# Rescheduling the RG-LRU gate, decay and a² work across the scalar, vector and Pool engines in the mixer loop, with matching moves of weight splits and the LRU norm sum

A Trainium2 kernel in raw Bass, reviewed for correctness before it was run.

## The reference

~~~python
import jax, jax.numpy as jnp
from jax import lax
import numpy as np
D_MODEL = 1024
BATCH = 1
SEQ = 512
DEPTH = 1
CHUNK = 64
N_META = 16
HEAD_DIM = 64
N_Q_HEADS = 8
N_KV_HEADS = 2
Q_PER_KV = N_Q_HEADS // N_KV_HEADS
ATTN_WIDTH = N_Q_HEADS * HEAD_DIM
KV_WIDTH = N_KV_HEADS * HEAD_DIM
WINDOW = 128
WINDOW_CHUNKS = WINDOW // CHUNK
LRU_WIDTH = D_MODEL // 2
LRU_BLOCKS = 8
LRU_BLOCK = LRU_WIDTH // LRU_BLOCKS
CONV_WIDTH = 4
LRU_C = 8.0
MIX_WIDTH = ATTN_WIDTH + LRU_WIDTH
IN_WIDTH = ATTN_WIDTH + 2 * KV_WIDTH + 2 * LRU_WIDTH
D_FF = 2816
EPS = 1e-6
ATTN_SCALE = HEAD_DIM ** -0.5
NEG_INF = -1e30
kernel_name = "hymba_rglru_swa_sink_macaron"
def rms_norm(x, g):
    xf = x.astype(jnp.float32)
    y = xf * lax.rsqrt(jnp.mean(xf * xf, axis=-1, keepdims=True) + EPS)
    return (y * g.astype(jnp.float32)).astype(x.dtype)
def swiglu(x, w_gate, w_up, w_down):
    return (jax.nn.silu(x @ w_gate) * (x @ w_up)) @ w_down
def sink_attention(q, k, v, valid, sinks):
    logits = jnp.einsum('bnqhgd,bnkhd->bhgnqk', q, k,
                        preferred_element_type=jnp.float32) * ATTN_SCALE
    logits = jnp.where(valid, logits, NEG_INF)
    s = sinks.astype(jnp.float32)[None, :, :, None, None, None]
    m = jnp.maximum(jnp.max(logits, axis=-1, keepdims=True), s)
    p = jnp.exp(logits - m)
    w = p / (jnp.sum(p, axis=-1, keepdims=True) + jnp.exp(s - m))
    return jnp.einsum('bhgnqk,bnkhd->bnqhgd', w.astype(v.dtype), v)
def windowed_chunk_attention(q, k, v, sinks):
    B, L = q.shape[0], q.shape[1]
    n_chunks = (L - N_META) // CHUNK
    out_meta = sink_attention(q[:, None, :N_META], k[:, None, :N_META], v[:, None, :N_META],
                              jnp.ones((1, 1, N_META), dtype=bool), sinks)
    out_meta = out_meta.reshape(B, N_META, ATTN_WIDTH)
    q_r = q[:, N_META:].reshape(B, n_chunks, CHUNK, N_KV_HEADS, Q_PER_KV, HEAD_DIM)
    k_r = k[:, N_META:].reshape(B, n_chunks, CHUNK, N_KV_HEADS, HEAD_DIM)
    v_r = v[:, N_META:].reshape(B, n_chunks, CHUNK, N_KV_HEADS, HEAD_DIM)
    k_meta = jnp.broadcast_to(k[:, None, :N_META], (B, n_chunks, N_META, N_KV_HEADS, HEAD_DIM))
    v_meta = jnp.broadcast_to(v[:, None, :N_META], (B, n_chunks, N_META, N_KV_HEADS, HEAD_DIM))
    chunk_ids = jnp.arange(n_chunks)[:, None]
    k_parts, v_parts = [k_meta], [v_meta]
    masks = [jnp.ones((n_chunks, N_META), dtype=bool)]
    for d in range(WINDOW_CHUNKS - 1, 0, -1):
        pad = ((0, 0), (d, 0), (0, 0), (0, 0), (0, 0))
        k_parts.append(jnp.pad(k_r[:, :n_chunks - d], pad))
        v_parts.append(jnp.pad(v_r[:, :n_chunks - d], pad))
        masks.append(jnp.broadcast_to(chunk_ids >= d, (n_chunks, CHUNK)))
    k_parts.append(k_r)
    v_parts.append(v_r)
    masks.append(jnp.ones((n_chunks, CHUNK), dtype=bool))
    keys = jnp.concatenate(k_parts, axis=2)
    vals = jnp.concatenate(v_parts, axis=2)
    valid = jnp.concatenate(masks, axis=-1)[:, None, :]
    out_real = sink_attention(q_r, keys, vals, valid, sinks)
    out_real = out_real.reshape(B, n_chunks * CHUNK, ATTN_WIDTH)
    return jnp.concatenate([out_meta, out_real], axis=1)
def causal_depthwise_conv(x, w, b):
    y = lax.conv_general_dilated(x, w[:, None, :].astype(x.dtype), window_strides=(1,),
                                 padding=[(CONV_WIDTH - 1, 0)],
                                 dimension_numbers=('NWC', 'WIO', 'NWC'),
                                 feature_group_count=x.shape[-1])
    return y + b
def rg_lru(x, w_a, b_a, w_x, b_x, lam):
    B, L, C = x.shape
    xb = x.reshape(B, L, LRU_BLOCKS, LRU_BLOCK)
    r = jax.nn.sigmoid(jnp.einsum('blhi,hij->blhj', xb, w_a) + b_a).reshape(B, L, C)
    i = jax.nn.sigmoid(jnp.einsum('blhi,hij->blhj', xb, w_x) + b_x).reshape(B, L, C)
    log_a = -LRU_C * r.astype(jnp.float32) * jax.nn.softplus(-lam.astype(jnp.float32))
    a = jnp.exp(log_a)
    u = jnp.sqrt(-jnp.expm1(2.0 * log_a)) * (i * x).astype(jnp.float32)
    def combine(left, right):
        a1, b1 = left
        a2, b2 = right
        return a1 * a2, a2 * b1 + b2
    _, h = lax.associative_scan(combine, (a, u), axis=1)
    return h.astype(x.dtype)
def hybrid_mixer(h, w_in, sinks, conv_w, conv_b, lru_wa, lru_ba, lru_wx, lru_bx,
                 lru_lambda, attn_out_norm, lru_out_norm, w_out):
    B, L, _ = h.shape
    proj = h @ w_in
    s1 = ATTN_WIDTH
    s2 = s1 + KV_WIDTH
    s3 = s2 + KV_WIDTH
    s4 = s3 + LRU_WIDTH
    q, k, v, x_lru, gate = jnp.split(proj, [s1, s2, s3, s4], axis=-1)
    q = q.reshape(B, L, N_KV_HEADS, Q_PER_KV, HEAD_DIM)
    k = k.reshape(B, L, N_KV_HEADS, HEAD_DIM)
    v = v.reshape(B, L, N_KV_HEADS, HEAD_DIM)
    y_attn = windowed_chunk_attention(q, k, v, sinks.reshape(N_KV_HEADS, Q_PER_KV))
    x_lru = causal_depthwise_conv(x_lru, conv_w, conv_b)
    y_lru = rg_lru(x_lru, lru_wa, lru_ba, lru_wx, lru_bx, lru_lambda) * jax.nn.gelu(gate)
    y = jnp.concatenate([rms_norm(y_attn, attn_out_norm), rms_norm(y_lru, lru_out_norm)], axis=-1)
    return y @ w_out
def setup_inputs(seed: int = 0) -> dict:
    key = jax.random.key(seed)
    ks = jax.random.split(key, 26)
    f32 = jnp.float32
    def nrm(k, shape, scale):
        return jax.random.normal(k, shape, f32) * scale
    def gain(k, shape):
        return 1.0 + 0.05 * jax.random.normal(k, shape, f32)
    a0 = jax.random.uniform(ks[14], (DEPTH, LRU_WIDTH), f32, minval=0.9, maxval=0.999)
    sig = a0 ** (1.0 / LRU_C)
    lru_lambda = jnp.log(sig) - jnp.log1p(-sig)
    return {
        "x": nrm(ks[0], (BATCH, SEQ, D_MODEL), 1.0),
        "meta_tokens": nrm(ks[1], (N_META, D_MODEL), 1.0),
        "ffn1_norm": gain(ks[2], (DEPTH, D_MODEL)),
        "ffn1_w_gate": nrm(ks[3], (DEPTH, D_MODEL, D_FF), D_MODEL ** -0.5),
        "ffn1_w_up": nrm(ks[4], (DEPTH, D_MODEL, D_FF), D_MODEL ** -0.5),
        "ffn1_w_down": nrm(ks[5], (DEPTH, D_FF, D_MODEL), D_FF ** -0.5),
        "mix_norm": gain(ks[6], (DEPTH, D_MODEL)),
        "w_in": nrm(ks[7], (DEPTH, D_MODEL, IN_WIDTH), D_MODEL ** -0.5),
        "attn_sinks": nrm(ks[8], (DEPTH, N_Q_HEADS), 1.0),
        "conv_w": nrm(ks[9], (DEPTH, CONV_WIDTH, LRU_WIDTH), CONV_WIDTH ** -0.5),
        "conv_b": nrm(ks[10], (DEPTH, LRU_WIDTH), 0.02),
        "lru_wa": nrm(ks[11], (DEPTH, LRU_BLOCKS, LRU_BLOCK, LRU_BLOCK), LRU_BLOCK ** -0.5),
        "lru_ba": nrm(ks[12], (DEPTH, LRU_BLOCKS, LRU_BLOCK), 0.02),
        "lru_wx": nrm(ks[13], (DEPTH, LRU_BLOCKS, LRU_BLOCK, LRU_BLOCK), LRU_BLOCK ** -0.5),
        "lru_bx": nrm(ks[15], (DEPTH, LRU_BLOCKS, LRU_BLOCK), 0.02),
        "lru_lambda": lru_lambda,
        "attn_out_norm": gain(ks[16], (DEPTH, ATTN_WIDTH)),
        "lru_out_norm": gain(ks[17], (DEPTH, LRU_WIDTH)),
        "w_out": nrm(ks[18], (DEPTH, MIX_WIDTH, D_MODEL), MIX_WIDTH ** -0.5),
        "ffn2_norm": gain(ks[19], (DEPTH, D_MODEL)),
        "ffn2_w_gate": nrm(ks[20], (DEPTH, D_MODEL, D_FF), D_MODEL ** -0.5),
        "ffn2_w_up": nrm(ks[21], (DEPTH, D_MODEL, D_FF), D_MODEL ** -0.5),
        "ffn2_w_down": nrm(ks[22], (DEPTH, D_FF, D_MODEL), D_FF ** -0.5),
        "final_norm": gain(ks[23], (D_MODEL,)),
    }
def reference(x, meta_tokens, ffn1_norm, ffn1_w_gate, ffn1_w_up, ffn1_w_down, mix_norm,
              w_in, attn_sinks, conv_w, conv_b, lru_wa, lru_ba, lru_wx, lru_bx, lru_lambda,
              attn_out_norm, lru_out_norm, w_out, ffn2_norm, ffn2_w_gate, ffn2_w_up,
              ffn2_w_down, final_norm):
    B = x.shape[0]
    meta = jnp.broadcast_to(meta_tokens[None].astype(x.dtype), (B, N_META, D_MODEL))
    h = jnp.concatenate([meta, x], axis=1)
    for l in range(DEPTH):
        h = h + 0.5 * swiglu(rms_norm(h, ffn1_norm[l]), ffn1_w_gate[l], ffn1_w_up[l], ffn1_w_down[l])
        h = h + hybrid_mixer(rms_norm(h, mix_norm[l]), w_in[l], attn_sinks[l], conv_w[l], conv_b[l],
                             lru_wa[l], lru_ba[l], lru_wx[l], lru_bx[l], lru_lambda[l],
                             attn_out_norm[l], lru_out_norm[l], w_out[l])
        h = h + 0.5 * swiglu(rms_norm(h, ffn2_norm[l]), ffn2_w_gate[l], ffn2_w_up[l], ffn2_w_down[l])
    h = rms_norm(h, final_norm)
    return h[:, N_META:]
_drawn_inputs = setup_inputs
def setup_inputs(seed=0):
    import zlib
    import numpy as np
    out = dict(_drawn_inputs(seed))
    spreads = {}
    factors = {'attn_sinks': 8.0, 'lru_ba': 8.0, 'lru_bx': 8.0, 'ffn2_norm': 3.917}
    for name, (base, spread) in spreads.items():
        noise = np.random.default_rng([zlib.crc32(name.encode()), seed]).standard_normal(out[name].shape)
        drawn = base * np.exp(spread * noise) if base else spread * noise
        out[name] = __import__('jax').numpy.asarray(drawn.astype(out[name].dtype))
    for name, factor in factors.items():
        out[name] = (out[name] * factor).astype(out[name].dtype)
    return out
~~~

## The kernel before

This version passed the check below.

Parts that the change does not touch are left out, as marked.

~~~python
import math
from contextlib import ExitStack
import concourse.bass as bass
from concourse import mybir
F32 = mybir.dt.float32
F32R = mybir.dt.float32r
ALU = mybir.AluOpType
ACT = mybir.ActivationFunctionType
AX_X = mybir.AxisListType.X
P = 128
D_MODEL, SEQ, N_META, D_FF = 1024, 512, 16, 2816
CHUNK, HEAD_DIM, LRU_WIDTH, CONV_WIDTH = 64, 64, 512, 4
EPS, LRU_C = 1e-6, 8.0
ATTN_SCALE = HEAD_DIM ** -0.5
L = N_META + SEQ
KD = D_MODEL // P
J = D_FF // P
HJ = J // 2
NB = LRU_WIDTH // P
NC = SEQ // CHUNK
KEYS = N_META + 2 * CHUNK
ATTN_WIDTH = NB * P
SLOTS, RAW = 4, 2
HALF = KD // 2 * P
U_GU = (0, 82)
U_DOWN = (44, 126)
U_IN, U_OUT = 60, 74
U_Q, U_V, U_X, U_BRANCH = U_IN + 1, U_IN + 1 + NB, U_IN + 2 + NB, U_IN + 2 + 2 * NB
GATES_IN = U_X + 2
TURNS = 2 * J // SLOTS
# ... lines 31 to 39 left out
OUT_PAIRS = (0, 1, 3)
READS_OUT = (_reads[0], _reads[1], TURNS, TURNS)
READS_FFN2 = tuple(READS_OUT[q] + (len(range(OUT_PAIRS.index(q), 2 * NB, 3)) if q in OUT_PAIRS else 0)
                   for q in range(4))
ALL = [(0, 0, L // 2), (1, L // 2, L // 2)]
REAL = [(0, N_META, SEQ)]
POOL_OUT, DVE_OUT = (0, 1), (2, 3, 4, 5, 6, 7)
OUT_ORDER = (2, 3, 4, 5, 0, 6, 7, 1)
TB = SEQ // P
VEC = {}
# ... lines 50 to 54 left out
NVEC = _at
def keys(c):
    return KEYS if c else KEYS - CHUNK
def build_layer(nc, x_t, ffn1_gu, ffn1_down, w_in, w_out, ffn2_gu, ffn2_down, gate_w, vecs, out_t):
    with ExitStack() as ctx:
        def sb(name, shape, dt=F32, where=ctx):
            return where.enter_context(nc.sbuf_tensor(name, shape, dt))
        def sem(name):
            return ctx.enter_context(nc.semaphore(name))
# ... lines 64 to 81 left out
        with ExitStack() as early:
            q_t = sb("q_t", [P, NB, SEQ], F32, early)
            k_win = sb("k_win", [P, NC, KEYS], F32, early)
        ya_head = sb("ya_head", [P, NB, SEQ], F32R)
        ya_tail = sb("ya_tail", [P, NB, SEQ], F32R)
# ... lines 87 to 97 left out
        yl_head = sb("yl_head", [P, NB, SEQ], F32R)
        v_win = sb("v_win", [P, NC, P])
        v_meta = sb("v_meta", [N_META, P])
        prob = sb("prob", [P, NB, KEYS])
        y_attn = sb("y_attn", [P, NB, SEQ])
        x_pad = sb("x_pad", [P, CONV_WIDTH - 1 + L])
        xc = sb("xc", [P, NB, L])
        r_a = sb("r_a", [P, NB, L])
        i_u = sb("i_u", [P, NB, L])
        a_sq = sb("a_sq", [P, L])
        gate_bd = sb("gate_bd", [P, 2, NB, P])
        ident = sb("ident", [P, P])
        small = sb("small", [P, 16, NB])
        rms_tok = {}
        diagonal = prob[:, :, :].rearrange("p b n -> p (b n)")[:, 0:SEQ]
        last_chunk_sq = y_attn[:, 0, :]
        ps = [ctx.enter_context(nc.psum_tensor(f"ps{i}", [P, 2, 512], F32)) for i in range(4)]
        ps_c, ps_d = ps[2], ps[3]
        token_sum = ps_c[:, 0, 0:64 * TB]
        y_scaled = (y_scaled_even[:, :, :], v_win[:, :, :].rearrange("p (a c) d -> p a (c d)", a=2))
        rstd_attn = x_pad[:, 0:SEQ]
        rstd_lru = rstd[:, N_META:L]
        x_landed = [sem(f"x_landed{k}") for k in range(KD)]
        vec_landed, bd_landed = sem("vec_landed"), sem("bd_landed")
        w_landed = [sem(f"w_landed{r}") for r in range(RAW)]
        half_landed, half_head, half_tail = sem("half_landed"), sem("half_head"), sem("half_tail")
        head_made, tail_made = sem("head_made"), sem("tail_made")
        units_done = sem("units_done")
        pair_read = [sem(f"pair_read{q}") for q in range(4)]
        const_made, mixer_const = sem("const_made"), sem("mixer_const")
        h_ready, xg_head_made, xg_tail_made = sem("h_ready"), sem("xg_head_made"), sem("xg_tail_made")
        sum_zero, square_made, sum_made = sem("sum_zero"), sem("square_made"), sem("sum_made")
        norm_summed, rms_made, rstd_made = sem("norm_summed"), sem("rms_made"), sem("rstd_made")
        silu_made, hid_made = sem("silu_made"), sem("hid_made")
        hid_head_made, hid_tail_made = sem("hid_head_made"), sem("hid_tail_made")
        dve_chain = sem("dve_chain")
        pool_chain, act_chain = sem("pool_chain"), sem("act_chain")
        lru_consts, lam_exp = sem("lru_consts"), sem("lam_exp")
        k_windows, v_turned, v_kept = sem("k_windows"), sem("v_turned"), sem("v_kept")
        scores_made, bias_made = sem("scores_made"), sem("bias_made")
        exp_made, prob_made = sem("exp_made"), sem("prob_made")
        p_turned, p_kept, pm_kept = sem("p_turned"), sem("p_kept"), sem("pm_kept")
        pv_made, ya_kept, ya_squared = sem("pv_made"), sem("ya_kept"), sem("ya_squared")
        conv_made, gate_ready, ix_made = sem("conv_made"), sem("gate_ready"), sem("ix_made")
        a_made, om_made, root_made, u_made = sem("a_made"), sem("om_made"), sem("root_made"), sem("u_made")
        gelu_made = sem("gelu_made")
        gates_made = sem("gates_made")
        yl_made, yl_squared, lru_summed = sem("yl_made"), sem("yl_squared"), sem("lru_summed")
        ya_head_made, ya_tail_made = sem("ya_head_made"), sem("ya_tail_made")
        yl_head_made, yl_tail_made = sem("yl_head_made"), sem("yl_tail_made")
        h_attn = sem("h_attn")
        last_square, identity_again, diagonal_made = sem("last_square"), sem("identity_again"), sem("diagonal_made")
        rstd_spread, rstd_kept, gained = sem("rstd_spread"), sem("rstd_kept"), sem("gained")
        out_made, pool_out_made, stored = sem("out_made"), sem("pool_out_made"), sem("stored")
        def unit_tiles(n):
            return HJ if (U_DOWN[0] <= n < U_IN or n >= U_DOWN[1]) else KD
        def col(name, i):
            return vec[:, VEC[name] + i:VEC[name] + i + 1]
        def plus(n, i, per):
            return n if i is None else i * per + n
        def block_of(t, k, i=None, per=0, cols=slice(0, L)):
            if i is None:
                return t[:, k, cols]
# ... lines 161 to 180 left out
        for n, which in enumerate((SUM_ATTN, SUM_LRU, SUM_FINAL)):
            rms_tok[which] = small[:, n, :]
        block = ctx.enter_context(nc.Block())
        @block.sync
# ... lines 185 to 227 left out
        def _(pe):
# ... lines 229 to 316 left out
            def turn_values():
                wait_read(pe, MIX_PLACE[U_V])
                pe.wait_ge(mixer_const, 2)
                for c in range(1, NC):
# ... lines 321 to 373 left out
            for b in range(NB):
                project(U_Q + b, REAL)
            for p in range(NC + 1):
                gates = U_V + p - GATES_IN
                def within(t):
                    if p == 1 and t == 1:
                        turn_values()
                    if p and t == (4 if p == 1 else 2):
                        turn_probs(p - 1)
                    if 0 <= gates < NB and t == 2:
                        lru_gate(gates, 0)
                    if p < NC and t == 3:
                        scores(p)
                    if p and t == (6 if p == 1 else 5):
                        values(p - 1)
                    if 0 <= gates < NB and t == 5:
                        lru_gate(gates, 1)
                project(U_V + p, ALL if U_V + p < U_BRANCH else REAL, within)
            for u in range(2 * NB):
                attn = u < NB
                head, tail = (ya_head, ya_tail) if attn else (yl_head, yl_tail)
                def before(t):
                    if u % NB == 0:
                        pe.wait_ge(ya_head_made if attn else yl_head_made, t % NB + 1)
                        pe.wait_ge(ya_tail_made if attn else yl_tail_made, t % NB + 1)
                    if u == 0 and t == 2:
                        pe.wait_ge(ya_squared, NC)
                        token_sums(sum_sq[:, N_META:L]).then_inc(norm_summed, 1)
                    if u == 1 and t == 4:
                        spread_rstd(0, ps_c[:, 1, :]).then_inc(rstd_spread, 1)
                    if u == 3 and t == 0:
                        pe.wait_ge(lru_summed, 1)
                        token_sums(a_sq[:, 0:SEQ]).then_inc(norm_summed, 1)
                    if u == 3 and t == 6:
                        spread_rstd(1, ps_c[:, 0, :]).then_inc(rstd_spread, 1)
                place = out_place(u)
                wait_read(pe, place, more=0)
                product(U_OUT + u, ps[place[0]], KD, lambda t: (head[:, t % NB, :], tail[:, t % NB, :]),
                        [(0, 0, SEQ)], before=before, group=NB)
            ffn(1, REAL)
            pe.wait_ge(sum_made, 4 * KD - 2)
            token_sums(sum_sq[:, N_META:L], last=False)
            pe.wait_ge(last_square, 1)
            token_sums(last_chunk_sq, first=False).then_inc(norm_summed, 1)
            spread_rstd(2, ps_d[:, 0, :]).then_inc(rstd_spread, 1)
            pe.matmul(ps_d[:, 1, :], ones[:, :], diagonal, start=True, stop=True).then_inc(rstd_spread, 1)
        @block.scalar
        def _(act):
            def split_head(n, i=None):
                cols = unit_tiles(n) * P
                act.wait_ge(w_landed[n % RAW], plus(16 * (n // RAW + 1), i, 16 * SLOTS // RAW))
# ... lines 425 to 429 left out
            def root(which, src, dst, width):
                act.wait_ge(norm_summed, which)
                act.activation(dst, src, ACT.Sqrt, scale=1.0 / width, bias=eps[:, 0:1]).then_inc(rms_made, 1)
            def token_root(which, width):
                root(which, token_sum.rearrange("p (b n) -> p b n", b=TB)[:, :, 0], rms_tok[which], width)
            def ffn(f, pieces):
                cols = span(pieces)
                def four(j, n, i=None):
                    for jj in (j, j + 1):
                        wait_read(act, gu_place(f, 2 * jj), i)
                        act.activation(gate_s[:, cols], gate_s[:, cols], ACT.Silu).then_inc(silu_made, 1)
                        split_head(n + 2 * (jj - j), i)
                        act.wait_ge(hid_made, plus(J * f + jj + 1, i, 2))
                        act.activation(block_of(hid_head, jj, i, 2, cols), up_s[:, cols],
                                       ACT.Copy).then_inc(hid_head_made, 1)
                        split_head(n + 2 * (jj - j) + 1, i)
                root(SUM_FFN1 if f == 0 else SUM_FFN2, banks(ps_c, pieces), by_piece(rstd[:, cols], pieces), D_MODEL)
                with act.Fori(0, TURNS - 1) as i:
                    four(0, U_GU[f] + SLOTS, i)
                four(J - 2, U_DOWN[f])
                def down(m, n, i=None):
                    if n is not None:
                        split_head(n, i)
                    if f == 0:
                        wait_read(act, down_place(f, m), i)
                        gain = vec[:, bass.ds(i * 2 + (VEC["mix"] + m), 1)] if i is not None else col("mix", m)
                        act.activation(block_of(xg_head, m, i, 2), block_of(h, m, i, 2), ACT.Copy,
                                       scale=gain).then_inc(xg_head_made, 1)
                    if n is not None:
                        split_head(n + 1, i)
                with act.Fori(0, 2 * KD // SLOTS - 1) as i:
                    for m in range(2):
# ... lines 462 to 467 left out
            for k in range(KD):
                act.wait_ge(x_landed[k], 16)
                act.activation(xg_head[:, k, :], h[:, k, :], ACT.Copy, scale=col("ffn1", k)).then_inc(xg_head_made, 1)
                if k == 0:
                    act.wait_ge(half_landed, 16)
                    act.activation(w_head[:, 0, 0:HALF], w_raw[:, 0, 0:HALF], ACT.Copy).then_inc(half_head, 1)
                if k == 1:
                    act.wait_ge(w_landed[0], 16)
                    act.activation(w_head[:, 0, HALF:KD * P], w_raw[:, 0, HALF:KD * P], ACT.Copy).then_inc(head_made, 1)
            split_head(1)
            for k in range(KD):
                if k >= 3:
                    act.wait_ge(sum_made, k - 2)
                dst = sum_sq if k == 0 else (gate_s, up_s)[k % 2]
                act.activation(dst[:, :], h[:, k, :], ACT.Square).then_inc(square_made, 1)
                if k == 3:
                    split_head(2)
            split_head(3)
            ffn(0, ALL)
            root(SUM_MIX, banks(ps_c, ALL), by_piece(rstd[:, :], ALL), D_MODEL)
            for u in range(NB + 1):
                split_head(U_IN + SLOTS + u)
                if u == 1:
                    act.wait_ge(lru_consts, 1)
                    act.activation(small[:, 1, :], small[:, 0, :], ACT.Exp, scale=-1.0).then_inc(lam_exp, 1)
            def keep_turned_values():
                act.wait_ge(v_turned, 1)
                act.activation(v_win[:, 1:NC, :].rearrange("p c d -> p (c d)"),
                               ps_d[:, :, :].rearrange("p a n -> p (a n)")[:, P:NC * P], ACT.Copy)
                act.activation(v_meta[:, :], ps_d[0:N_META, 0, 0:P], ACT.Copy).then_inc(v_kept, 1)
            def exps(c):
# ... lines 499 to 503 left out
                for b in range(NB):
                    act.activation(prob[:, b, 0:n], ps_c[:, b // 2, (b % 2) * KEYS:(b % 2) * KEYS + n], ACT.Exp,
                                   scale=ATTN_SCALE, bias=small[:, 8, b:b + 1], accum_out=small[:, 9, b:b + 1])
                act.activation(small[:, 11, :], small[:, 10, :], ACT.Exp).then_inc(exp_made, 1)
            def keep_probs(c):
                n = keys(c) - N_META
                act.wait_ge(p_turned, c + 1)
                if c:
                    act.wait_ge(pv_made, c)
                act.activation(p_t[0:n, :], ps_d[0:n, 0, :], ACT.Copy).then_inc(p_kept, 1)
            def keep_gate(b, g):
                act.wait_ge(gates_made, 2 * b + g + 1)
                q = MIX_PLACE[g, b][0]
                act.activation(by_piece((r_a, i_u)[g][:, b, :], ALL), banks(ps[q], ALL), ACT.Copy).then_inc(pair_read[q], 1)
            def gate_sigmoids(b):
                for g, gate in enumerate((r_a, i_u)):
                    wait_read(act, MIX_PLACE[g, b])
                    act.activation(gate[:, b, :], gate[:, b, :], ACT.Sigmoid, bias=col(("ba", "bx")[g], b)).then_inc(gate_ready, 1)
            def decay(b):
                act.wait_ge(lru_consts, 2)
                act.wait_ge(gate_ready, 2 * b + 1)
                act.activation(one_m_a2[:, b, :], r_a[:, b, :], ACT.Tanh, scale=small[:, 7, b:b + 1])
                act.activation(r_a[:, b, :], r_a[:, b, :], ACT.Exp, scale=small[:, 6, b:b + 1]).then_inc(act_chain, 1)
                act.wait_ge(act_chain, b + 1)
                if b:
                    act.wait_ge(om_made, b)
                act.activation(a_sq[:, :], r_a[:, b, :], ACT.Square).then_inc(a_made, 1)
            for p in range(NC + 1):
                gates = U_V + p - GATES_IN
                if 0 < p < 6:
                    split_head(U_V + p + SLOTS - 1)
                if p == 1:
                    keep_turned_values()
                if p:
                    keep_probs(p - 1)
                if 0 <= gates < NB:
                    keep_gate(gates, 0)
                if p == 6:
                    fetch_table(ACT.Exp)
                if p == 7:
                    decay(1)
                if p < NC:
                    exps(p)
                if 0 <= gates < NB:
                    keep_gate(gates, 1)
                if p == 5:
                    for b in range(NB - 1):
                        gate_sigmoids(b)
                if p >= 6:
                    decay((0, 2, 3)[p - 6])
                    split_head(U_V + p + SLOTS - 1)
                if p == 6:
                    gate_sigmoids(NB - 1)
            def lru_root(b):
                act.wait_ge(om_made, b + 1)
                act.activation(one_m_a2[:, b, :], one_m_a2[:, b, :], ACT.Sqrt).then_inc(root_made, 1)
            lru_root(0)
            lru_root(1)
            act.wait_ge(ya_kept, NC)
            for b in range(NB):
                act.activation(ya_head[:, b, :], y_attn[:, b, :], ACT.Copy, scale=col("attn", b)).then_inc(ya_head_made, 1)
            lru_root(2)
            token_root(SUM_ATTN, ATTN_WIDTH)
            lru_root(3)
            split_head(U_OUT + NB - 1)
            for b in range(NB):
                wait_read(act, MIX_PLACE[U_BRANCH + b])
                act.activation(gelu[:, b, :], gelu[:, b, :], ACT.Gelu_apprx_tanh).then_inc(gelu_made, 1)
            act.wait_ge(ya_tail_made, NB)
            for b in range(NB):
                for y in (2 * b, 2 * b + 1):
                    if y < NB:
                        act.wait_ge(yl_made, y + 1)
                        yb = r_a[:, y, 0:SEQ]
                        act.activation(yl_head[:, y, :], yb, ACT.Copy, scale=col("lru", y)).then_inc(yl_head_made, 1)
                        act.activation(y_attn[:, y, :] if y else a_sq[:, 0:SEQ], yb, ACT.Square).then_inc(yl_squared, 1)
                if b == 2:
                    token_root(SUM_LRU, LRU_WIDTH)
                split_head(U_OUT + NB + b)
            for u in range(NB):
                split_head(U_GU[1] + u)
                act.wait_ge(h_ready, u + 1)
                for k in (2 * u, 2 * u + 1):
                    act.activation(xg_head[:, k, N_META:L], h[:, k, N_META:L], ACT.Copy,
                                   scale=col("ffn2", k)).then_inc(xg_head_made, 1)
            ffn(1, REAL)
            fetch_table(ACT.Sqrt)
            for m in POOL_OUT:
                act.wait_ge(sum_made, 3 * KD + m)
                act.activation(h[:, m, N_META:L], h[:, m, N_META:L], ACT.Copy, scale=col("final", m)).then_inc(gained, 1)
            wait_read(act, down_place(1, KD - 1))
            act.activation(last_chunk_sq, h[:, KD - 1, N_META:L], ACT.Square).then_inc(last_square, 1)
            token_root(SUM_FINAL, D_MODEL)
            act.wait_ge(rstd_spread, 4)
            act.activation(rstd[:, N_META:L], ps_d[:, 1, :], ACT.Copy).then_inc(rstd_kept, 1)
        @block.vector
        def _(dve):
            chained = [0]
            def chain(ins):
                chained[0] += 1
                ins.then_inc(dve_chain, 1)
                dve.wait_ge(dve_chain, chained[0])
            def split_tail(n, i=None):
                cols = unit_tiles(n) * P
                dve.wait_ge(head_made, plus(n + 1, i, SLOTS))
                dve.tensor_tensor(w_tail[:, n % SLOTS, 0:cols], w_raw[:, n % RAW, 0:cols],
                                  w_head[:, n % SLOTS, 0:cols].bitcast(F32), ALU.subtract).then_inc(tail_made, 1)
            def tail_of(dst, src, gain, head):
                return dve.scalar_tensor_tensor(out=dst, in0=src, scalar=gain, in1=head.bitcast(F32),
                                                op0=ALU.mult, op1=ALU.subtract)
            def invert(which, ap):
                dve.wait_ge(rms_made, which)
                dve.reciprocal(ap, ap).then_inc(rstd_made, 1)
                dve.wait_ge(rstd_made, which)
            def scaled(place, dst, pieces):
                q = place[0]
                dve.tensor_tensor(by_piece(dst, pieces), banks(ps[q], pieces),
                                  by_piece(rstd[:, span(pieces)], pieces), ALU.mult).then_inc(pair_read[q], 1)
            def ffn(f, pieces):
                cols = span(pieces)
# ... lines 624 to 681 left out
            def lru_exponents():
# ... lines 683 to 699 left out
                dve.tensor_scalar(s[:, 6, :], s[:, 5, :], -LRU_C, None, ALU.mult)
                dve.tensor_scalar(s[:, 7, :], s[:, 5, :], LRU_C, None, ALU.mult).then_inc(lru_consts, 1)
                chain(dve.tensor_scalar(s[:, 12, :], vcols("sink"), -1.0, None, ALU.mult))
            dve.wait_ge(units_done, U_IN)
            invert(SUM_MIX, rstd[:, :])
# ... lines 705 to 707 left out
            project(U_IN, k_t[:, :], ALL)
            split_tail(U_IN + SLOTS)
            wait_read(dve, MIX_PLACE[U_IN])
            w = NC - 1
            chunks = k_t[:, N_META:L].rearrange("p (w n) -> p w n", w=NC)
            dve.tensor_copy(k_win[:, 1:NC, N_META:N_META + CHUNK], chunks[:, 0:w, :])
            dve.tensor_copy(k_win[:, 1:NC, N_META + CHUNK:KEYS], chunks[:, 1:NC, :])
            dve.tensor_copy(k_win[:, 1:NC, 0:N_META],
                            k_t[:, 0:N_META].unsqueeze(1).broadcast_to([P, w, N_META])).then_inc(k_windows, 1)
            for b in range(NB):
                project(U_Q + b, q_t[:, b, :], REAL)
                split_tail(U_Q + SLOTS + b)
                if b == 0:
                    lru_exponents()
            def softmax_bias(c):
                dve.wait_ge(scores_made, c + 1)
                chain(dve.tensor_reduce(small[:, 13, :].rearrange("p (a b) -> p a b", a=2),
                                        ps_c[:, :, 0:2 * KEYS].rearrange("p a (b n) -> p a b n", b=2)[:, :, :, 0:keys(c)],
                                        AX_X, ALU.max))
                chain(dve.scalar_tensor_tensor(out=small[:, 8, :], in0=small[:, 13, :], scalar=-ATTN_SCALE,
                                               in1=small[:, 12, :], op0=ALU.mult, op1=ALU.min))
                dve.tensor_tensor(small[:, 10, :], vcols("sink"), small[:, 8, :], ALU.add).then_inc(bias_made, 1)
            def softmax_scale(c):
                n = keys(c)
                dve.wait_ge(exp_made, c + 1)
                chain(dve.tensor_tensor(small[:, 14, :], small[:, 9, :], small[:, 11, :], ALU.add))
                chain(dve.reciprocal(small[:, 15, :], small[:, 14, :]))
                dve.tensor_tensor(prob[:, :, 0:n], prob[:, :, 0:n],
                                  small[:, 15, :].unsqueeze(2).broadcast_to([P, NB, n]),
                                  ALU.mult).then_inc(prob_made, 1)
            def keep_meta_probs(c):
                dve.wait_ge(p_turned, c + 1)
# ... lines 740 to 744 left out
                dve.tensor_copy(y_attn[:, :, c * CHUNK:(c + 1) * CHUNK],
                                ps_d[:, 1, 0:NB * CHUNK].rearrange("p (b q) -> p b q", b=NB)).then_inc(ya_kept, 1)
            def conv_tap(b, tap):
                last = CONV_WIDTH - 1
                weight = col("conv_w", tap * NB + b)
                if tap == last:
                    wait_read(dve, MIX_PLACE[U_X + b])
                    dve.wait_ge(mixer_const, 3)
                    chain(dve.tensor_scalar(xc[:, b, :], x_pad[:, last:last + L], weight, col("conv_b", b),
                                            ALU.mult, ALU.add))
                    return
                ins = dve.scalar_tensor_tensor(out=xc[:, b, :], in0=x_pad[:, tap:tap + L], scalar=weight,
                                               in1=xc[:, b, :], op0=ALU.mult, op1=ALU.add)
                if tap:
                    chain(ins)
                else:
                    ins.then_inc(conv_made, 1)
            def one_less_a_squared(b):
                dve.wait_ge(a_made, b + 1)
                dve.scalar_tensor_tensor(out=one_m_a2[:, b, :], in0=a_sq[:, :], scalar=1.0,
                                         in1=one_m_a2[:, b, :], op0=ALU.add, op1=ALU.mult).then_inc(om_made, 1)
            def states(b):
                dve.wait_ge(u_made, b + 1)
                chain(dve.tensor_tensor_scan(xc[:, b, :], r_a[:, b, :], i_u[:, b, :], 0.0, ALU.mult, ALU.add))
            for p in range(NC + 1):
                conv = p - 2 if 0 <= p - 2 < NB else None
                if p == 1:
                    project(U_V, v_t[:, :], ALL)
                elif conv is not None:
                    if conv:
                        dve.wait_ge(conv_made, conv)
                    project(U_X + conv, x_pad[:, CONV_WIDTH - 1:], ALL)
                elif p:
                    b = p - 2 - NB
                    project(U_BRANCH + b, gelu[:, b, :], REAL)
                if 0 < p < 6:
                    split_tail(U_V + p + SLOTS - 1)
                if p == 7:
                    one_less_a_squared(0)
                if conv is not None:
                    conv_tap(conv, 3)
                if p > 1:
                    keep_meta_probs(p - 1)
                if conv is not None:
                    conv_tap(conv, 2)
                if p < NC:
                    softmax_bias(p)
                if p == 1:
                    keep_meta_probs(0)
                if conv is not None:
                    conv_tap(conv, 1)
                    conv_tap(conv, 0)
                if p in (7, 8):
                    one_less_a_squared(p - 6)
                if p:
                    keep_values(p - 1)
                if p < NC:
                    softmax_scale(p)
                if 6 <= p < NC:
                    split_tail(U_V + p + SLOTS - 1)
            for b in range(NB):
                dve.wait_ge(ya_head_made, b + 1)
                tail_of(ya_tail[:, b, :], y_attn[:, b, :], col("attn", b), ya_head[:, b, :]).then_inc(ya_tail_made, 1)
            one_less_a_squared(3)
            project(U_OUT - 1, gelu[:, NB - 1, :], REAL)
            split_tail(U_OUT + NB - 2)
            split_tail(U_OUT + NB - 1)
            def token_rstd(which):
                rms = rms_tok[which]
                invert(which, rms)
                for b in range(TB):
                    dve.tensor_scalar(diagonal[:, b * P:(b + 1) * P], ident[:, :], rms[:, b:b + 1], None,
                                      ALU.mult).then_inc(diagonal_made, 1)
            def out_scaled(u, factor):
                dve.wait_ge(units_done, U_OUT + u + 1)
                place = out_place(u)
                dve.tensor_tensor(y_scaled[u % 2], ps[place[0]][:, :, :],
                                  factor.unsqueeze(1).broadcast_to([P, 2, SEQ]), ALU.mult).then_inc(pair_read[place[0]], 1)
            for b in range(NB):
                states(b)
                if b == 0:
                    token_rstd(SUM_ATTN)
            for b in range(NB):
                dve.wait_ge(gelu_made, b + 1)
                dve.tensor_tensor(r_a[:, b, 0:SEQ], gelu[:, b, :], xc[:, b, N_META:L], ALU.mult).then_inc(yl_made, 1)
            dve.wait_ge(rstd_spread, 1)
            chain(dve.tensor_copy(rstd_attn, ps_c[:, 1, :]))
            for b in range(NB):
                for y in (2 * b, 2 * b + 1):
                    if y < NB:
                        dve.wait_ge(yl_head_made, y + 1)
                        tail_of(yl_tail[:, y, :], r_a[:, y, 0:SEQ], col("lru", y), yl_head[:, y, :]).then_inc(yl_tail_made, 1)
                if b == 2:
                    token_rstd(SUM_LRU)
                if b > 1:
                    dve.wait_ge(h_attn, b - 1)
                out_scaled(b, rstd_attn)
                split_tail(U_OUT + NB + b)
            dve.wait_ge(rstd_spread, 2)
            chain(dve.tensor_copy(rstd_lru, ps_c[:, 0, :]))
            dve.wait_ge(h_attn, NB)
            for u in range(NB):
# ... lines 847 to 852 left out
                if u < NB - 1:
                    split_tail(U_GU[1] + u)
                dve.wait_ge(h_ready, u + 1)
                for k in (2 * u, 2 * u + 1):
                    dve.wait_ge(xg_head_made, 2 * KD + k + 1)
                    tail_of(xg_tail[:, k, N_META:L], h[:, k, N_META:L], col("ffn2", k),
                            xg_head[:, k, N_META:L]).then_inc(xg_tail_made, 1)
            split_tail(U_GU[1] + NB - 1)
            ffn(1, REAL)
            dve.wait_ge(identity_again, 1)
            token_rstd(SUM_FINAL)
            dve.wait_ge(rstd_spread, 3)
            for m in DVE_OUT:
                dve.scalar_tensor_tensor(out=h[:, m, N_META:L], in0=h[:, m, N_META:L], scalar=col("final", m),
                                         in1=ps_d[:, 0, :], op0=ALU.mult, op1=ALU.mult).then_inc(out_made, 1)
        @block.gpsimd
        def _(pool):
            chained = [0]
            def chain(ins):
                chained[0] += 1
                ins.then_inc(pool_chain, 1)
                pool.wait_ge(pool_chain, chained[0])
            def identity(made):
                chain(pool.memset(ident[:, :], 0.0))
# ... lines 877 to 882 left out
            def add_square(v, k, cols, i=None):
                hk = block_of(h, k, i, 2, cols)
                pool.tensor_tensor(square[:, cols], hk, hk, ALU.mult).then_inc(square_made, 1)
                pool.wait_ge(square_made, plus(KD * v + k + 1, i, 2))
                pool.tensor_tensor(sum_sq[:, cols], sum_sq[:, cols], square[:, cols], ALU.add).then_inc(sum_made, 1)
                pool.wait_ge(sum_made, plus(KD * v + k, i, 2))
            def ffn(f, pieces):
                cols = span(pieces)
                with pool.Fori(0, J // 2) as i:
                    for j in range(2):
                        pool.wait_ge(silu_made, plus(J * f + j + 1, i, 2))
                        wait_read(pool, gu_place(f, 2 * j + 1), i)
                        pool.tensor_tensor(up_s[:, cols], gate_s[:, cols], up_s[:, cols], ALU.mult).then_inc(hid_made, 1)
                        pool.wait_ge(hid_head_made, plus(J * f + j + 1, i, 2))
                        pool.tensor_tensor(block_of(hid_tail, j, i, 2, cols), up_s[:, cols],
                                           block_of(hid_head, j, i, 2, cols).bitcast(F32),
                                           ALU.subtract).then_inc(hid_tail_made, 1)
                v = 2 * f + 1
                clear_sum(SUM_MIX if f == 0 else SUM_FINAL)
                with pool.Fori(0, KD // 2 - 1) as i:
                    for m in range(2):
                        wait_read(pool, down_place(f, m), i)
                        add_square(v, m, cols, i)
                for m in range(KD - 2, KD - f):
                    wait_read(pool, down_place(f, m))
                    add_square(v, m, cols)
            pool.memset(ones[:, :], 1.0)
            pool.memset(eps[:, :], EPS).then_inc(const_made, 1)
            ffn(0, ALL)
            pool.wait_ge(units_done, U_IN)
            pool.memset(gate_bd[:, :, :, :], 0.0).then_inc(mixer_const, 1)
            identity(mixer_const)
            pool.memset(x_pad[:, 0:CONV_WIDTH - 1], 0.0).then_inc(mixer_const, 1)
            pool.wait_ge(norm_summed, SUM_MIX)
            for c in range(NC):
                for b in {5: (0, 1, 2), 6: (3,)}.get(c, ()):
                    pool.wait_ge(gate_ready, 2 * b + 2)
                    pool.wait_ge(conv_made, b + 1)
                    pool.tensor_tensor(i_u[:, b, :], i_u[:, b, :], xc[:, b, :], ALU.mult).then_inc(ix_made, 1)
                t0 = c * CHUNK
                pool.wait_ge(ya_kept, c + 1)
                sq = square[:, 0:NB * CHUNK].rearrange("p (b q) -> p b q", b=NB)
                two = square[:, NB * CHUNK:NB * CHUNK + 2 * CHUNK].rearrange("p (b q) -> p b q", b=2)
                yc = y_attn[:, :, t0:t0 + CHUNK]
                chain(pool.tensor_tensor(sq, yc, yc, ALU.mult))
                chain(pool.tensor_tensor(two, sq[:, 0:2, :], sq[:, 2:4, :], ALU.add))
                pool.tensor_tensor(sum_sq[:, N_META + t0:N_META + t0 + CHUNK], two[:, 0, :], two[:, 1, :],
                                   ALU.add).then_inc(ya_squared, 1)
            for b in range(NB):
                pool.wait_ge(ix_made, b + 1)
                pool.wait_ge(root_made, b + 1)
                pool.tensor_tensor(i_u[:, b, :], i_u[:, b, :], one_m_a2[:, b, :], ALU.mult).then_inc(u_made, 1)
            lru_sum = a_sq[:, 0:SEQ]
            for b in range(1, NB):
                pool.wait_ge(yl_squared, b + 1)
# ... lines 938 to 954 left out
            for n, m in enumerate(POOL_OUT):
                pool.wait_ge(gained, n + 1)
                pool.tensor_tensor(h[:, m, N_META:L], h[:, m, N_META:L], rstd[:, N_META:L],
                                   ALU.mult).then_inc(pool_out_made, 1)
def kernel(x, meta_tokens, ffn1_norm, ffn1_w_gate, ffn1_w_up, ffn1_w_down, mix_norm, w_in, attn_sinks, conv_w, conv_b,
           lru_wa, lru_ba, lru_wx, lru_bx, lru_lambda, attn_out_norm, lru_out_norm, w_out, ffn2_norm, ffn2_w_gate,
# ... lines 961 to 978 left out
    q, k, v, x_lru, branch = np.split(w, np.cumsum([ATTN_WIDTH, P, P, LRU_WIDTH]), axis=1)
    w_in_units = units(tiles(np.concatenate([k, q[:, heads], v, x_lru, branch], axis=1), KD, U_OUT - U_IN)
                       .transpose(1, 0, 2, 3))
    w = np.asarray(w_out[0])
# ... lines 983 to 1002 left out
    args = {name: nc.dram_tensor(name, a.shape, mybir.dt.from_np(a.dtype), kind="ExternalInput").ap()
            for name, a in arrays.items()}
    args["out_t"] = nc.dram_tensor("out_t", (KD, P, SEQ), F32, kind="ExternalOutput").ap()
# ... lines 1006 to 1010 left out
~~~

## The change

The change spreads the RG-LRU work evenly through the attention chunk loop. Sigmoids run for two blocks at a time at p = 4 and 6, and the Tanh/Exp decays run for two blocks at p = 5 and 7, so the scalar engine switches tables in batches. The square of a moves from the scalar engine to Pool, with `decay_made` and `a_sq_made` replacing `act_chain` and `a_made`. Weight splits move to the head of every trip, and the LRU token sum is issued a few matmuls earlier in the output projection.

~~~diff
--- before.py
+++ after.py
@@ -130,17 +130,18 @@
         norm_summed, rms_made, rstd_made = sem("norm_summed"), sem("rms_made"), sem("rstd_made")
         silu_made, hid_made = sem("silu_made"), sem("hid_made")
         hid_head_made, hid_tail_made = sem("hid_head_made"), sem("hid_tail_made")
         dve_chain = sem("dve_chain")
-        pool_chain, act_chain = sem("pool_chain"), sem("act_chain")
+        pool_chain = sem("pool_chain")
         lru_consts, lam_exp = sem("lru_consts"), sem("lam_exp")
         k_windows, v_turned, v_kept = sem("k_windows"), sem("v_turned"), sem("v_kept")
         scores_made, bias_made = sem("scores_made"), sem("bias_made")
         exp_made, prob_made = sem("exp_made"), sem("prob_made")
         p_turned, p_kept, pm_kept = sem("p_turned"), sem("p_kept"), sem("pm_kept")
         pv_made, ya_kept, ya_squared = sem("pv_made"), sem("ya_kept"), sem("ya_squared")
         conv_made, gate_ready, ix_made = sem("conv_made"), sem("gate_ready"), sem("ix_made")
-        a_made, om_made, root_made, u_made = sem("a_made"), sem("om_made"), sem("root_made"), sem("u_made")
+        decay_made = sem("decay_made")
+        a_sq_made, om_made, root_made, u_made = sem("a_sq_made"), sem("om_made"), sem("root_made"), sem("u_made")
         gelu_made = sem("gelu_made")
         gates_made = sem("gates_made")
         yl_made, yl_squared, lru_summed = sem("yl_made"), sem("yl_squared"), sem("lru_summed")
         ya_head_made, ya_tail_made = sem("ya_head_made"), sem("ya_tail_made")
@@ -400,9 +401,9 @@
                         pe.wait_ge(ya_squared, NC)
                         token_sums(sum_sq[:, N_META:L]).then_inc(norm_summed, 1)
                     if u == 1 and t == 4:
                         spread_rstd(0, ps_c[:, 1, :]).then_inc(rstd_spread, 1)
-                    if u == 3 and t == 0:
+                    if u == 2 and t == 5:
                         pe.wait_ge(lru_summed, 1)
                         token_sums(a_sq[:, 0:SEQ]).then_inc(norm_summed, 1)
                     if u == 3 and t == 6:
                         spread_rstd(1, ps_c[:, 0, :]).then_inc(rstd_spread, 1)
@@ -522,39 +523,31 @@
             def decay(b):
                 act.wait_ge(lru_consts, 2)
                 act.wait_ge(gate_ready, 2 * b + 1)
                 act.activation(one_m_a2[:, b, :], r_a[:, b, :], ACT.Tanh, scale=small[:, 7, b:b + 1])
-                act.activation(r_a[:, b, :], r_a[:, b, :], ACT.Exp, scale=small[:, 6, b:b + 1]).then_inc(act_chain, 1)
-                act.wait_ge(act_chain, b + 1)
-                if b:
-                    act.wait_ge(om_made, b)
-                act.activation(a_sq[:, :], r_a[:, b, :], ACT.Square).then_inc(a_made, 1)
+                act.activation(r_a[:, b, :], r_a[:, b, :], ACT.Exp, scale=small[:, 6, b:b + 1]).then_inc(decay_made, 1)
             for p in range(NC + 1):
                 gates = U_V + p - GATES_IN
-                if 0 < p < 6:
+                if p:
                     split_head(U_V + p + SLOTS - 1)
                 if p == 1:
                     keep_turned_values()
                 if p:
                     keep_probs(p - 1)
                 if 0 <= gates < NB:
                     keep_gate(gates, 0)
-                if p == 6:
+                if p in (5, 7):
                     fetch_table(ACT.Exp)
-                if p == 7:
-                    decay(1)
                 if p < NC:
                     exps(p)
                 if 0 <= gates < NB:
                     keep_gate(gates, 1)
-                if p == 5:
-                    for b in range(NB - 1):
-                        gate_sigmoids(b)
-                if p >= 6:
-                    decay((0, 2, 3)[p - 6])
-                    split_head(U_V + p + SLOTS - 1)
-                if p == 6:
-                    gate_sigmoids(NB - 1)
+                if p in (4, 6):
+                    gate_sigmoids(p - 4)
+                    gate_sigmoids(p - 3)
+                if p in (5, 7):
+                    decay(p - 5)
+                    decay(p - 4)
             def lru_root(b):
                 act.wait_ge(om_made, b + 1)
                 act.activation(one_m_a2[:, b, :], one_m_a2[:, b, :], ACT.Sqrt).then_inc(root_made, 1)
             lru_root(0)
@@ -562,10 +555,10 @@
             act.wait_ge(ya_kept, NC)
             for b in range(NB):
                 act.activation(ya_head[:, b, :], y_attn[:, b, :], ACT.Copy, scale=col("attn", b)).then_inc(ya_head_made, 1)
             lru_root(2)
+            lru_root(3)
             token_root(SUM_ATTN, ATTN_WIDTH)
-            lru_root(3)
             split_head(U_OUT + NB - 1)
             for b in range(NB):
                 wait_read(act, MIX_PLACE[U_BRANCH + b])
                 act.activation(gelu[:, b, :], gelu[:, b, :], ACT.Gelu_apprx_tanh).then_inc(gelu_made, 1)
@@ -759,9 +752,9 @@
                     chain(ins)
                 else:
                     ins.then_inc(conv_made, 1)
             def one_less_a_squared(b):
-                dve.wait_ge(a_made, b + 1)
+                dve.wait_ge(a_sq_made, b + 1)
                 dve.scalar_tensor_tensor(out=one_m_a2[:, b, :], in0=a_sq[:, :], scalar=1.0,
                                          in1=one_m_a2[:, b, :], op0=ALU.add, op1=ALU.mult).then_inc(om_made, 1)
             def states(b):
                 dve.wait_ge(u_made, b + 1)
@@ -776,16 +769,18 @@
                     project(U_X + conv, x_pad[:, CONV_WIDTH - 1:], ALL)
                 elif p:
                     b = p - 2 - NB
                     project(U_BRANCH + b, gelu[:, b, :], REAL)
-                if 0 < p < 6:
+                if p:
                     split_tail(U_V + p + SLOTS - 1)
-                if p == 7:
-                    one_less_a_squared(0)
+                if p in (6, 8):
+                    one_less_a_squared(p - 6)
                 if conv is not None:
                     conv_tap(conv, 3)
                 if p > 1:
                     keep_meta_probs(p - 1)
+                if p in (6, 8):
+                    one_less_a_squared(p - 5)
                 if conv is not None:
                     conv_tap(conv, 2)
                 if p < NC:
                     softmax_bias(p)
@@ -793,22 +788,16 @@
                     keep_meta_probs(0)
                 if conv is not None:
                     conv_tap(conv, 1)
                     conv_tap(conv, 0)
-                if p in (7, 8):
-                    one_less_a_squared(p - 6)
                 if p:
                     keep_values(p - 1)
                 if p < NC:
                     softmax_scale(p)
-                if 6 <= p < NC:
-                    split_tail(U_V + p + SLOTS - 1)
             for b in range(NB):
                 dve.wait_ge(ya_head_made, b + 1)
                 tail_of(ya_tail[:, b, :], y_attn[:, b, :], col("attn", b), ya_head[:, b, :]).then_inc(ya_tail_made, 1)
-            one_less_a_squared(3)
             project(U_OUT - 1, gelu[:, NB - 1, :], REAL)
-            split_tail(U_OUT + NB - 2)
             split_tail(U_OUT + NB - 1)
             def token_rstd(which):
                 rms = rms_tok[which]
                 invert(which, rms)
@@ -914,9 +903,14 @@
             identity(mixer_const)
             pool.memset(x_pad[:, 0:CONV_WIDTH - 1], 0.0).then_inc(mixer_const, 1)
             pool.wait_ge(norm_summed, SUM_MIX)
             for c in range(NC):
-                for b in {5: (0, 1, 2), 6: (3,)}.get(c, ()):
+                for b in {5: (0, 1), 7: (2, 3)}.get(c, ()):
+                    pool.wait_ge(decay_made, b + 1)
+                    if b:
+                        pool.wait_ge(om_made, b)
+                    pool.tensor_tensor(a_sq[:, :], r_a[:, b, :], r_a[:, b, :], ALU.mult).then_inc(a_sq_made, 1)
+                for b in {4: (0, 1), 6: (2, 3)}.get(c, ()):
                     pool.wait_ge(gate_ready, 2 * b + 2)
                     pool.wait_ge(conv_made, b + 1)
                     pool.tensor_tensor(i_u[:, b, :], i_u[:, b, :], xc[:, b, :], ALU.mult).then_inc(ix_made, 1)
                 t0 = c * CHUNK
~~~

## The check

The check is the build for the chip, then a run in the instruction-level simulator with its race detector on. The run must end, and the outputs must be finite and agree with the reference within bounds. The ways it can end:

A. it passes
B. a data race: two accesses to the same memory (SBUF, PSUM or DRAM) that nothing orders, a PSUM bank conflict among them
C. a semaphore race: a wait that different increments can meet, or an increment or clear that is not ordered with a wait and can change what the wait sees
D. deadlock or hang: instructions wait on each other for ever, whether the build finds the cycle, the simulator stops, or the run times out
E. NaN or inf turns up in an output or on the way
F. wrong values: finite, but they differ from the reference by more than the check allows
G. a read of memory that was never written or still holds another tile's data, or an access out of bounds
H. the build refuses the kernel: no space, an operand or instruction that the hardware rules do not allow, or a check of the builder such as low-precision accumulation
I. the chip stops the program with an error

## The review, before the run

**`a_sq`, one buffer for four blocks.** This is the riskiest place, because its writer moves from the scalar engine to Pool.
- Pool waits `decay_made >= b+1` and, for b > 0, `om_made >= b`. It then writes and increments `a_sq_made`. Vector reads after `a_sq_made >= b+1` and increments `om_made`. Each overwrite therefore follows the previous read.
- Before block 0, Pool has passed `units_done >= U_IN`, so FFN1 has finished with any shared storage.
- The scalar engine later writes `a_sq[:, 0:SEQ]` for y = 0. `lru_root(3)` precedes it and waits `om_made >= 4`.

**`one_m_a2` and `r_a`.** Tanh and then Exp run in order on one engine, and `decay_made` sits on the Exp. Vector inherits that order through Pool's `a_sq_made`. The removed `act_chain` wait only protected the scalar Square's read of `r_a`, and that read is gone. Vector overwrites `r_a` only after `u_made`, which follows Pool's read of it.

**Gate order.** `gates = p - 3`. Blocks 0 and 1 are copied out at p = 3 and 4, and their sigmoids run at the end of p = 4. Blocks 2 and 3 are copied at p = 5 and 6, with sigmoids at the end of p = 6. `wait_read` covers the scalar engine's read of its own copy. The decays at p = 5 and 7 find `gate_ready` already at 4 and 8.

**Deadlock, traced by trip.**
- p = 6: vector `one_less_a_squared(0)` needs Pool at the start of c = 5. That needs c = 4 finished (`ya_kept >= 5` from vector p = 5, `gate_ready >= 4` from scalar p = 4) and `decay_made >= 1` from scalar p = 5. All are earlier work.
- Block 1 needs `om_made >= 1`, issued just before. No wait in between depends on it.
- p = 8: block 2 needs c = 6 finished (`ya_kept >= 7` from vector p = 7, `gate_ready >= 8`) and `decay_made >= 3` from scalar p = 7. Pool's block 3 needs `om_made >= 3`, from block 2. Only afterwards does c = 7 need `ya_kept >= 8`, which vector supplies later in p = 8.

**Weight splits.** Heads run 64..68, then 69..76 for p = 1..8, then 77. Tails run 64, 65..68, 69..76, then 77. None is skipped or doubled. Unit U_V+p+3 takes the slot of U_V+p−1, which PE finished in the previous trip. Vector's `project` at the same p already waits for that unit. The raw slot needs the tail from two trips earlier. The new early splits at p = 6..8 follow the pattern already used at p = 1..5.

**LRU sum at `u == 2 and t == 5`.** `lru_summed` needs four `yl_squared`. The scalar engine produces y = 2, 3 after `split_head(78)`, which needs only output unit u = 0. Nothing on that path needs u = 2 complete. `token_sum` in `ps_c` bank 0 is free: the spread at u = 1, t = 4 came from the inverted RMS, so the scalar read is over. Vector's `rstd_attn` copy reads bank 1. Output pairs are 0, 1 and 3, so no accumulation is disturbed.

**`lru_root(3)` before `token_root(SUM_ATTN)`.** Its `om_made >= 4` comes from vector p = 8, before any wait on the attention RMS. `root_made` still rises in block order.

**Pool gate product.** It moves to c = 4 and 6. `conv_made` reaches 2 at vector p = 3 and 4 at p = 5, and later readers still wait `ix_made` and `u_made`.

**Numerics.** a·a replaces Square(a) in fp32, and (1 + a²)·tanh is unchanged. Shapes are equal, Pool touches only SBUF, and the semaphore count is unchanged.

**Least trust.** The storage of `one_m_a2` is declared in omitted lines, and blocks 0 and 1 are now written at p = 5 instead of 6 and 7. `q_t`, `k_win` and the probability buffers all stay live past p = 6, so the older version could not have shared with them. The temporaries `k_t` and `v_t` should be dead by p = 1. The two calls of the unseen `fetch_table` are separated by the scalar engine's waits on its own later work.

Chances: A 0.90, B 0.04, C 0.01, D 0.03, E 0.003, F 0.007, G 0.005, H 0.004, I 0.001.

Forecast: A.

## The result

The version passed the check.

## Which parts matter

Each of these was run through the same check:

- the change without its part at lines 803 to 918 (from `if 6 <= p < NC:`) of the kernel before: deadlocked ("DeadlockException: Deadlock detected! / simulate(): machine quiescent with 22 timeline(s) still parked — deadlock: /   core 0 I-1790: parked on DeviceAcquire { device: Engine { engine: PE, component: WAIT_STAGE }, role: OTHER, parts: DeviceParts { mask: 65535, mode: 0 } }")

## Why

**The run with a part left out.** The left-out part contains Pool's new a² loop, which holds the only `.then_inc(a_sq_made, 1)` in the printed code. It also contains the removals of the older `split_tail` and `one_less_a_squared(3)` calls, and the move of Pool's gate product to c = 4 and 6.

Without it, vector's first wait on the new semaphore stands in trip p = 6. After `project` and `split_tail`, `one_less_a_squared(0)` issues `dve.wait_ge(a_sq_made, b + 1)`, with value 1, and nothing raises it. The doubled `split_tail` at the end of p = 6 and the second `one_less_a_squared(3)` come later in vector's order, so they are not needed to explain the stop.

Vector's `softmax_bias(6)` and `keep_values(5)` also stand after that wait, so the engines that need them cannot go on. The tool line names only PE; this reading of it comes from the code. Read so, the run shows that vector's new waits cannot arrive without Pool's increments. It does not test any single guard inside Pool's loop.

**One `a_sq` for four blocks.** Pool writes block b after `pool.wait_ge(decay_made, b + 1)` and, for b > 0, `pool.wait_ge(om_made, b)`. Vector reads after `a_sq_made >= b + 1` and then raises `om_made`. Without the `om_made` wait, Pool could overwrite block 0 while vector still reads it (not run). `lru_root(3)` waits `om_made >= 4` before the scalar engine uses `a_sq` again for squares.

**No cycle between vector and Pool.**
- Vector's p = 6 needs Pool's a² at the head of c = 5. Finishing c = 4 before it needs `ya_kept >= 5`, raised in vector's p = 5, and `gate_ready >= 4`, raised in the scalar engine's p = 4. `decay_made >= 1` comes from the scalar engine's p = 5.
- Vector's p = 8 needs the head of c = 7. Finishing c = 6 needs `ya_kept >= 7`, from p = 7, and `gate_ready >= 8`, from p = 6. `decay_made >= 3` comes from p = 7.

The place of the a² loop inside a Pool trip matters. It stands before `pool.wait_ge(ya_kept, c + 1)`. At c = 7 that wait asks for 8, raised by `keep_values(7)`, which vector reaches only after `one_less_a_squared(2)` and `(3)`. With the loop below the wait, each engine would wait for the other (not run).

**`r_a` and `one_m_a2`.** Tanh reads `r_a` before Exp overwrites it on the same engine, and `decay_made` sits on the Exp. Vector gets that order through Pool's `a_sq_made`. Vector's later overwrite of `r_a` follows `a_sq_made >= 4`, so Pool's reads are over.

**Weight splits.** In the loop `U_V + p + SLOTS - 1` is 68 + p, giving units 69 to 76, then 77 after the loop, on both engines. Keeping the old `split_tail(U_OUT + NB - 2)` would split unit 76 twice and put `tail_made` one ahead (not run).

**The earlier LRU sum.** PE now waits `lru_summed` at u = 2, t = 5. The fourth `yl_squared` follows `split_head(78)`, whose slot was last used by unit 74, which is u = 0. So, as far as the printed lines show, the wait does not depend on u = 2. The sum goes to `ps_c`, while the output pairs are 0, 1 and 3.

**Numerics.** a·a takes the place of `ACT.Square`, and the values stayed inside the bounds.

**Not settled.** No run isolates the LRU sum move, the `lru_root(3)` move or the scalar engine's regrouping. The storage of `one_m_a2`, the body of `wait_read`, the rest of `split_head` and the waits in `exps` are in left-out lines; the pass covers them only as a whole.

## On a chip

The Trainium skill's page "ScalarE: Activation LUTs" gives measured `exp` errors of up to 165 ULP on trn2, and nothing shown says whether the simulator models those tables, so the error margin on a chip is open. The page "SBUF — State Buffer" says a Pool operation that reads SBUF and a vector operation with two SBUF inputs block one another on the shared port pair, so moving a² to Pool may cost time that the check does not judge.

## The review in hindsight

The forecast was right. The deciding step was the trace by trip: "`one_less_a_squared(0)` needs Pool at the start of c = 5", followed by naming the earlier work behind each count. That is the dependency whose supply the run with a part left out removes, and that run deadlocks. The remark that c = 7 needs `ya_kept >= 8` "Only afterwards" caught the placement that keeps vector's p = 8 free of a cycle.

The split count (69 to 76, then 77) and the `split_head(78)` argument for the LRU sum also hold against the printed lines, though the wait of `split_head` for its slot is in left-out lines. The doubt about the storage of `one_m_a2` was fairly marked as resting on left-out lines, and the pass answers it for this check. No real flaw stands out.

## What to carry to other kernels

When a step moves to another engine, move its increment and every wait on it together: in the run above, leaving the waits without the new producer deadlocked the kernel. For a buffer shared by several blocks, check both directions, the "made" count before the read and the "done" count before the next write. For each new wait, list the producer's earlier waits in code order and confirm that each is met by work that does not itself depend on anything after the waiter.
